# A change to a kernel

A Trainium2 kernel in Tile. Each change is traced through the code before it is run; then its result is given, and at the end why.

## The inputs

From the reference program:

~~~python
D_MODEL = 1024
BATCH = 1
SEQ = 1024
DEPTH = 1
SSM_WIDTH = D_MODEL // 2
SSM_GROUP_CH = 16
SSM_GROUPS = SSM_WIDTH // SSM_GROUP_CH
SSM_STATE = 64
SGU_WIDTH = D_MODEL // 2
SGU_HEADS = 8
SGU_HEAD_DIM = SGU_WIDTH // SGU_HEADS
SGU_CHUNK = 128
IN_WIDTH = SSM_WIDTH + 2 * SGU_WIDTH
N_GROUPS = 4
EXPERTS_PER_GROUP = 8
N_EXPERTS = N_GROUPS * EXPERTS_PER_GROUP
TOP_K = 2
D_FF_EXPERT = D_MODEL // 2
EXPERT_BLOCK = 128
RMS_EPS = 1e-6
LN_EPS = 1e-5
kernel_name = "hybrid_s5_sgu_hmoe_block"
_first_inputs = setup_inputs
_narrow_inputs = setup_inputs
~~~

## The kernel

This version passes the check below. Parts that the changes do not touch are left out, as marked.

~~~python
import math
from contextlib import ExitStack
import concourse.bass as bass
import concourse.tile as tile
from concourse import mybir
from concourse._compat import with_exitstack
from concourse.masks import make_identity
F32 = mybir.dt.float32
F32R = mybir.dt.float32r
BF16 = mybir.dt.bfloat16
I32 = mybir.dt.int32
U32 = mybir.dt.uint32
AF = mybir.ActivationFunctionType
OP = mybir.AluOpType
AX = mybir.AxisListType
PSUM = bass.MemoryType.PSUM
DRAM = bass.MemoryType.DRAM
P = 128
NT = 1024
DM = 1024
KD = DM // P
NJ = 8
CH = 128
NPAIR = 16
NSTATE = 64
HCH = 16
GB = 8
NBLK = 4
NEXP = 32
DFF = 512
KF = DFF // P
RMS_EPS = 1e-6
LN_EPS = 1e-5
N16 = 6
N4 = 25
# ... lines 36 to 43 stand in the diff
@with_exitstack
def hybrid_block(ctx: ExitStack, tc: tile.TileContext, ins, out):
    nc = tc.nc
    V, A, G, T = nc.vector, nc.scalar, nc.gpsimd, nc.tensor
    x = ins["x"][0]
    pool = ctx.enter_context(tc.tile_pool(name="sb", bufs=1))
    psum = ctx.enter_context(tc.tile_pool(name="ps", bufs=1, space=PSUM))
    dram = ctx.enter_context(tc.tile_pool(name="dr", bufs=1, space=DRAM))
    uid = [0]
    def name(base):
        uid[0] += 1
        return f"{base}_{uid[0]}"
    def k16(nm, shape, dt=F32):
        return pool.tile([P] + shape, dt, name=name(nm), tag="k16", bufs=N16)
    def k4(nm, shape, dt=F32):
        return pool.tile([P] + shape, dt, name=name(nm), tag="k4", bufs=N4)
    def const(nm, shape, dt=F32):
        return pool.tile(shape, dt, name=nm, tag=nm, bufs=1)
    def tmp(nm, shape, dt=F32, bufs=2):
        return pool.tile(shape, dt, name=name(nm), tag=nm, bufs=bufs)
    def ps_mm():
        return psum.tile([P, 512], F32, name=name("mm"), tag="mm", bufs=4)
    def ps_aux():
        return psum.tile([P, 512], F32, name=name("aux"), tag="aux", bufs=4)
    def tt(o, a, b, op, eng=V):
        eng.tensor_tensor(out=o, in0=a, in1=b, op=op)
    def stt(o, a, s, b, op0, op1, **kw):
        V.scalar_tensor_tensor(out=o, in0=a, scalar=s, in1=b, op0=op0, op1=op1, **kw)
    def ts(o, a, s1, s2=None, op0=OP.mult, op1=None, eng=V):
        if op1 is None:
            eng.tensor_scalar(out=o, in0=a, scalar1=s1, scalar2=None, op0=op0)
        else:
            eng.tensor_scalar(out=o, in0=a, scalar1=s1, scalar2=s2, op0=op0, op1=op1)
    def gtt(o, a, b, op):
        tt(o, a, b, op, G)
    def gts(o, a, s1, s2=None, op0=OP.mult, op1=None):
        ts(o, a, s1, s2, op0, op1, G)
    def act_copy(o, a):
        A.activation(out=o, in_=a, func=AF.Copy)
    def split(raw, hi, lo, eng=V):
        A.activation(out=hi, in_=raw, func=AF.Copy)
        tt(lo, raw, hi.bitcast(F32), OP.subtract, eng)
    def mm3(ps, lh, ll, rh, rl, first, last):
        T.matmul(out=ps, lhsT=lh, rhs=rh, start=first, stop=False)
        T.matmul(out=ps, lhsT=lh, rhs=rl, start=False, stop=False)
        T.matmul(out=ps, lhsT=ll, rhs=rh, start=False, stop=last)
    def rsqrt_steps(o, a, n):
        t4 = tmp("rs", [P, 4, 8])
        y, t, p, q = (t4[:, i, :n] for i in range(4))
        yi = y.bitcast(I32)
        V.tensor_scalar(out=yi, in0=a.bitcast(I32), scalar1=1, scalar2=None, op0=OP.arith_shift_right)
        ts(p, a, 0.375 * 0.140625 ** 2)
        V.tensor_scalar(out=yi, in0=yi, scalar1=-1.0, scalar2=float(0x609F76E4), op0=OP.mult, op1=OP.add)
# ... lines 97 to 111 left out
        for _ in rsqrt_steps(o, a, n):
            pass
    class Weight:
        def __init__(self, shape, sources, make=None, scale=None):
# ... lines 116 to 124 left out
        def split(self):
            if self.parts is None:
                self.load()
                if self.make:
                    self.parts = self.make()
                else:
                    self.parts = k4("wh", self.shape, F32R), k4("wl", self.shape, F32R)
                split(self.raw, *self.parts)
# ... lines 133 to 136 left out
    def cols(src, k0, nk, n0, n, make=None, scale=None):
# ... lines 138 to 167 left out
    ident = const("ident", [P, P])
    make_identity(nc, ident)
    mask16 = const("mask16", [P, HCH])
    V.tensor_reduce(out=mask16, in_=ident.rearrange("p (g h) -> p h g", h=HCH), axis=AX.X, op=OP.add)
    vrow = k4("vrow", [P])[0:64]
    rows = {}
    at = 0
    for nm, src, n in (("c", ins["c"][0], 8), ("g1", ins["norm1_g"][0], 8), ("b1", ins["b_ada"][0, 0:2 * DM], 16),
                       ("bg", ins["b_gate"][0], 16), ("bglu", ins["b_glu"][0], 4), ("lng", ins["sgu_ln_g"][0], 4),
                       ("dsk", ins["ssm_d"][0].rearrange("g h -> (g h)"), 4)):
        nc.scalar.dma_start(out=vrow[at:at + n, :], in_=src.rearrange("(k p) -> k p", p=P))
        rows[nm] = (at, n)
# ... lines 180 to 195 left out
    xt = [k4("x", [DM]) for _ in range(NJ)]
# ... lines 197 to 211 left out
    V.tensor_copy(out=vcol[:, 0:nrow], in_=vps[:, 0:nrow])
    def col(nm, i=0, n=1):
# ... lines 214 to 218 left out
    S = {}
    def ssm_params():
# ... lines 221 to 226 left out
        def sm(n=1):
# ... lines 228 to 250 left out
        def gcmul(o, a, b, n):
            m1, m2 = (spt[:, i:i + 16].rearrange("p a b -> p (a b)")[:, 0:32 * n].rearrange("p (c r n) -> p c r n", c=2, n=n)
# ... lines 253 to 277 left out
        G.tensor_copy(out=prow[:, 2, :].rearrange("r (t n) -> r t n", t=2),
                      in_=dt2[:, :, None].to_broadcast([16, 2, NSTATE]))
# ... lines 280 to 292 left out
        xth = sm(2)
# ... lines 294 to 296 left out
        V.reciprocal(out=den, in_=den)
# ... lines 298 to 322 left out
        for _ in range(2):
# ... lines 324 to 343 left out
        m1, m2 = (spt[:, i:i + 16] for i in (32, 48))
# ... lines 345 to 366 left out
        G.tensor_copy(out=ph[:, 0, :, 0], in_=cs)
# ... lines 368 to 379 left out
        for t, base, lv in ((rl, 3, 4), (rh, 7, 3)):
# ... lines 381 to 385 left out
        for nm, t in (("pw", pw), ("rv", rv), ("rh", rh), ("fb", fb), ("rl", rl)):
            S[nm] = t[:, 0], t[:, 1]
        S.update(ct=(ct_re, ct_im), cb=(cb[:, 0], cb[:, 1]), mag8=mag8)
# ... lines 389 to 402 left out
    def build_tables(b):
# ... lines 404 to 407 left out
        sb = k4("sbr", [2, 512])
# ... lines 409 to 423 left out
        ps = [ps_aux(), ps_aux()]
# ... lines 425 to 440 left out
        kp = kpf.rearrange("p (q h) -> p q h", h=HCH)
        V.memset(kp[:, 8:15, :], 0.0)
        V.tensor_copy(out=kp[:, 0:8, :], in_=kps[:, 0:P].rearrange("p (j h) -> p j h", j=8))
        stt(kp[:, 7, :], mask16, col("dsk", b), kp[:, 7, :], OP.mult, OP.add)
        yield
        ps = [ps_aux(), ps_aux()]
# ... lines 447 to 449 left out
        tv = tb[:, 1024:2048].rearrange("p (g i h) -> p g i h", g=GB, i=8)
        for hf in range(2):
# ... lines 452 to 459 left out
        sl = slice(4 * h, 4 * h + 4)
# ... lines 461 to 476 left out
    def mod_block(b):
# ... lines 478 to 485 left out
        tps = ps_aux()
# ... lines 487 to 495 left out
    def xl(k, sl):
# ... lines 497 to 518 left out
        for i, _ in enumerate(ssm_params()):
# ... lines 520 to 522 left out
        for _ in range(3):
# ... lines 524 to 529 left out
        for t_, src in ((br, ins["ssm_b_re"][0]), (bi, ins["ssm_b_im"][0])):
            for s in range(2):
                nc.sync.dma_start(out=t_[s * 64:(s + 1) * 64], in_=src.rearrange("(r t) n h -> t n r h", t=2)[s])
        for w, src in enumerate((ins["ssm_c_re"][0], ins["ssm_c_im"][0])):
# ... lines 534 to 576 left out
    def ssm(b):
        tb = tabs[b]
        ps = [ps_aux(), ps_aux()]
# ... lines 580 to 583 left out
        for hf in range(2):
            act_copy(ut[:, hf * 4:hf * 4 + 4, :].rearrange("p g c -> p (g c)"), ps[hf])
        yield
        sps = [ps_aux(), ps_aux()]
# ... lines 588 to 625 left out
        ps = [ps_aux(), ps_aux()]
# ... lines 627 to 640 left out
        ps = [ps_aux(), ps_aux()]
# ... lines 642 to 645 left out
        for hf in range(2):
# ... lines 647 to 683 left out
        G.affine_select(out=wsr, in_=wsr, pattern=[[0, 8], [-1, P]], compare_op=OP.is_ge, fill=0.0, base=0, channel_multiplier=1)
        yield
        yield
        ps = [ps_aux(), ps_aux()]
# ... lines 688 to 691 left out
        for hf in range(2):
# ... lines 693 to 695 left out
        ps = ps_aux()
# ... lines 697 to 704 left out
        sl = slice(m * P, (m + 1) * P)
# ... lines 706 to 711 left out
        V.bn_stats(out=st, in_=zv)
        mv = tmp("bmv", [P, 2])
        V.bn_aggr(out=mv, in_=st)
# ... lines 715 to 731 left out
        sl = slice(m * P, (m + 1) * P)
# ... lines 733 to 767 left out
    for ct, hf in ((0, 0), (1, 0), (0, 1), (1, 1), (2, 0), (2, 1), (3, 0), (3, 1)):
# ... lines 769 to 814 left out
    def branch_units(d):
# ... lines 816 to 837 left out
        order = [(0, 0), (1, 0), (0, 1), (1, 1)]
        for n in range(2):
            pair = order[2 * n:2 * n + 2]
# ... lines 841 to 862 left out
    rk = {}
    def mod_rows(which, eng):
        for i in which:
# ... lines 866 to 888 left out
            pss = [ps_aux(), ps_aux()]
            for h in range(2):
                hs = slice(h * 512, (h + 1) * 512)
                T.matmul(out=pss[h], lhsT=rk["onef"], rhs=hi[:, hs], start=True, stop=False)
                T.matmul(out=pss[h], lhsT=rk["onef"], rhs=lo[:, hs], start=False, stop=True)
            for h in range(2):
                hs = slice(h * 512, (h + 1) * 512)
                if i == 4:
                    stt(o[:, hs], pss[h], 1.0, n2[:, hs], OP.add, OP.mult)
                else:
                    act_copy(o[:, hs], pss[h])
            yield
            if i == 3:
                assert 4 in rowv
                yield from fold_router()
    def fold_router():
        wr, gcol = rk["wr"], rk["gcol"]
        sht = k4("sht", [KD, P])
        for i in (4, 3):
            pss = [ps_aux(), ps_aux()]
            for k in range(KD):
                T.transpose(pss[k // 4][:, k % 4 * P:(k % 4 + 1) * P], rowv[i][:, k * P:(k + 1) * P], ident)
            yield
            for h in range(2):
                if i == 4:
                    act_copy(gcol[:, 4 * h:4 * h + 4], pss[h].rearrange("p (k z) -> p k z", z=P)[:, :, 0])
                else:
                    act_copy(sht[:, 4 * h:4 * h + 4].rearrange("p k z -> p (k z)"), pss[h])
            yield
        ps = ps_aux()
        for k in range(KD):
            T.matmul(out=ps[:, 0:36], lhsT=sht[:, k], rhs=wr[:, k], start=(k == 0), stop=(k == KD - 1))
        yield
        tt(rk["cb"], rk["cb"], ps[:, 0:36], OP.add)
        tt(wr, wr, gcol[:, :, None].to_broadcast([P, KD, 36]), OP.mult)
    def bcast_row(src, nm):
        t = k4(nm, [DM])
        nc.sync.dma_start(out=t, in_=src.rearrange("(o n) -> o n", o=1).to_broadcast([P, DM]))
        return t
    ones = const("ones", [P, P], BF16)
    before = const("before", [P, P], BF16)
    cum = const("cum", [P, NEXP], BF16)
# ... lines 931 to 938 stand in the diff
        big = k4("rk", [DM])
        at = [0]
        def take(nm, shape):
            n = 1
            for v in shape:
                n *= v
            t = big[:, at[0]:at[0] + n]
            at[0] += n
            if len(shape) == 2:
                t = t.rearrange("p (a b) -> p a b", a=shape[0])
            if len(shape) == 3:
                t = t.rearrange("p (a b c) -> p a b c", a=shape[0], b=shape[1])
            rk[nm] = t
            return t
        wr = take("wr", [KD, 36])
        take("gcol", [KD])
        cb = take("cb", [36])
        iota = take("iota", [P])
        desc = take("desc", [8])
# ... lines 958 to 963 stand in the diff
                                in_=ins["w_router_expert"][0, g].rearrange("(k p) e -> p k e", p=P))
        nc.sync.dma_start(out=cb[:, 0:4], in_=ins["b_router_group"][0].rearrange("(o n) -> o n", o=1).to_broadcast([P, 4]))
        nc.sync.dma_start(out=cb[:, 4:36], in_=ins["b_router_expert"][0].rearrange("g e -> (g e)").rearrange("(o n) -> o n", o=1).to_broadcast([P, 32]))
        G.iota(iota, pattern=[[1, P]], base=0, channel_multiplier=0, allow_small_or_imprecise_dtypes=True)
        G.iota(desc, pattern=[[-1, 8]], base=8, channel_multiplier=0, allow_small_or_imprecise_dtypes=True)
        G.iota(row[:, :, :, 0], pattern=[[0, 2], [P, NJ]], base=0, channel_multiplier=1)
# ... lines 970 to 1015 stand in the diff
    retired = []
    def plan():
        whole, after, free = list(FIRST), {}, []
        m = 0
        for i in range(len(FIRST), len(order)):
            lead = max(LEAST, LEAD - (i - len(FIRST)) // PER)
            while m < i - lead:
                m += 1
                free.append(whole[m])
            free.sort()
            whole.append(free.pop())
            while i > len(FIRST) + PER * (LEAD - 4) and len(free) > 0 and free[-1]:
                retired.append((m, free.pop()))
            after.setdefault(m, []).append(i)
        return whole, after
    whole, loads_after = plan()
    raws = {}
    loaded = [0]
# ... lines 1034 to 1040 stand in the diff
    def h_load(j):
        t = k4("h", [DM])
        nc.sync.dma_start(out=t, in_=x[j * P:(j + 1) * P, :])
        hres.append(t)
    def h_store(j):
        nc.scalar.dma_start(out=hbuf[j * P:(j + 1) * P, :], in_=hres[j])
    x2s, hts = {}, {}
    nrm = const("nrm", [P, NJ, 5])
    def h_half(j, n):
        if n == 0:
            x2s[j], hts[j] = k4("xn2", [DM]), k4("ht", [KD, P])
        ns = slice(n * 512, (n + 1) * 512)
        A.activation(out=hts[j][:, 4 * n:4 * n + 4].rearrange("p k c -> p (k c)"), in_=hres[j][:, ns], func=AF.Square,
# ... lines 1054 to 1056 left out
    def norm2(j):
        ht, x2 = hts[j], x2s[j]
        tiles = next(g for g in GROUPS if j in g)
        B = len(tiles)
        def turn(hf):
            ps = ps_aux()
            for k in range(4):
                T.transpose(ps[:, k * P:(k + 1) * P], hres[j][:, (4 * hf + k) * P:(4 * hf + k + 1) * P], ident)
            o = ht[:, 4 * hf:4 * hf + 4].rearrange("p k c -> p (k c)")
            if j == NJ - 1 and hf == 0:
                V.tensor_copy(out=o, in_=ps)
            else:
                act_copy(o, ps)
        turn(0)
        ms, r = nrm[:, j, 3:4], nrm[:, j, 4:5]
        ts(nrm[:, j, 2:3], nrm[:, j, 0:1], 1.0 / DM, RMS_EPS, OP.mult, OP.add)
        stt(ms, nrm[:, j, 1:2], 1.0 / DM, nrm[:, j, 2:3], OP.mult, OP.add)
# ... lines 1074 to 1077 left out
        lps = ps_aux()
        for k in range(KD):
            T.matmul(out=lps[:, 0:36], lhsT=ht[:, k], rhs=rk["wr"][:, k], start=(k == 0), stop=(k == KD - 1))
        for hf in range(2):
            hs = slice(hf * 512, (hf + 1) * 512)
# ... lines 1083 to 1090 left out
        L = groups[tiles][:, 0:36 * B].rearrange("p (t n) -> p t n", t=B)
# ... lines 1092 to 1097 left out
    def route(tiles, L):
        B = len(tiles)
        last = tiles[-1] == NJ - 1
        rt = groups[tiles]
        at = [36 * B]
        def take(*shape):
            n = 1
            for v in shape:
                n *= v
            t = rt[:, at[0]:at[0] + n]
            at[0] += n
            assert at[0] <= DM
            if len(shape) == 2:
                t = t.rearrange("p (a b) -> p a b", a=shape[0])
            if len(shape) == 3:
                t = t.rearrange("p (a b c) -> p a b c", a=shape[0], b=shape[1])
            return t
# ... lines 1115 to 1150 left out
        tt(o2, ee, per_g(et), OP.is_equal)
        tt(mk[:, 1].rearrange("p t (g e) -> p t g e", g=4), o2, per_g(oh4), OP.mult)
        tt(mb, mk[:, 0], mk[:, 1], OP.add)
        for _ in range(WAIT.get(tiles, (1, 1))[0]):
# ... lines 1155 to 1157 left out
        pps = ps_aux()
        for t in range(B):
            o = pps[:, t * NEXP:(t + 1) * NEXP]
            T.matmul(out=o, lhsT=before, rhs=mb[:, t], start=True, stop=False)
            if t == 1:
                T.matmul(out=o, lhsT=ones, rhs=mb[:, 0], start=False, stop=False)
            T.matmul(out=o, lhsT=ones, rhs=cum, start=False, stop=True)
        sl = slice(tiles[0], tiles[-1] + 1)
        row, ids = rk["row"][:, :, sl], rk["ids"][:, sl]
        wv = row.bitcast(F32)[:, :, :, 1]
        ohr = k4("ohr", [DM])
# ... lines 1169 to 1171 left out
        ts(dn, ex, 1.0, None, OP.add)
        V.reciprocal(out=pg, in_=pg)
        V.reciprocal(out=dn, in_=dn)
        for q in range(2):
            tt(js[:, q], mk[:, q], pps[:, 0:B * NEXP].rearrange("p (t e) -> p t e", t=B), OP.mult)
        tt(wv[:, 0], dn, pg, OP.mult)
        reduce(pos, js, OP.add)
        tt(wv[:, 1], wv[:, 0], ex, OP.mult)
        pairs = [(q, t) for q in range(2) for t in range(B)]
        for q, t in pairs:
            gts(rhs[:, q, t, 0], mk[:, q, t], ids[:, t:t + 1])
            ts(oh[:, q, t], rk["iota"], pos[:, q, t:t + 1], None, OP.is_equal)
            ts(rhs[:, q, t, 1], mk[:, q, t], wv[:, q, t:t + 1], None, OP.mult)
        for _ in range(WAIT.get(tiles, (1, 1))[1]):
            yield
        tps = ps_aux()
        for i, (q, t) in enumerate(pairs):
            T.matmul(out=tps[:, 0:64], lhsT=oh[:, q, t], rhs=rhs[:, q, t].rearrange("p a e -> p (a e)"),
                     start=(i == 0), stop=(i == len(pairs) - 1))
# ... lines 1191 to 1197 stand in the diff
        def scatter():
            for q, t in pairs:
                ins_ = G.indirect_dma_start(out=table[:, :], out_offset=bass.IndirectOffsetOnAxis(ap=adi[:, q, t:t + 1], axis=0),
                                            in_=row[:, q, t], in_offset=None, bounds_check=NT * NEXP - 1, oob_is_err=False)
                for prev in scatters:
                    tc.declare_no_dep(ins_.ins, prev.ins, reason="each token and choice has its own row")
                scatters.append(ins_)
        for t in range(B):
            tt(cum, cum, mb[:, t], OP.add)
        own = k4("own", [B])
        gts(own, mb[:, :, NEXP - 1], 1.0, float(NONE), OP.add, OP.mult)
        gtt(own, own, ids, OP.add)
        G.tensor_copy(out=oidx[:, sl], in_=own)
        if tiles[-1] >= NJ - 2:
            late_rows.append(scatter)
# ... lines 1213 to 1217 left out
    def out_mm(j, n, ks):
        if ks[0] == 0:
            ops[j, n] = ps_mm()
        ns = slice(n * 512, (n + 1) * 512)
# ... lines 1222 to 1224 left out
    def out_read(j, n):
        ns = slice(n * 512, (n + 1) * 512)
        tt(hres[j][:, ns], hres[j][:, ns], ops[j, n], OP.add)
        h_half(j, n)
        if n == 1:
            h_store(j)
            side.append(norm2(j))
    def out_prep(j):
        def f():
            if j < NJ:
                merged_split(j)
                h_load(j)
                for _ in range(PRELOAD.get(j, 0)):
                    load_next()
# ... lines 1239 to 1251 left out
    for j in range(2, NJ):
        halves = [range(0, 4), range(4, KD)]
        run = [(n, range(KD)) for n in range(2)]
        if j == NJ - 2:
            run = [(n, ks) for n in range(2) for ks in halves]
        if j == NJ - 1:
            run = [(n, range(k, k + 2)) for k in range(0, KD, 2) for n in range(2)]
        for i, (n, ks) in enumerate(run):
            unit([], lambda j=j, n=n, ks=ks: out_mm(j, n, ks), (lambda j=j, n=n: out_read(j, n)) if ks[-1] == KD - 1 else None,
                 out_prep(j + 1) if i == 0 else load_next if (j, i) == (NJ - 1, LATE) else None)
    SGU = 19
    TB2 = 11
    ROWS = 21
    ROWP = 20
    starts[first_gate + ROWS] = [mod_rows([4, 3], V)]
    starts[first_gate + ROWP] = [mod_rows([2, 5], G)]
    for at_, g in ((first_gate + 3, ssm(0)), (first_gate + 7, ssm(1)), (first_gate + TB2, build_tables(2)),
                   (first_gate + TB2 + 6, build_tables(3)), (first_gate + 19, ssm(2)), (first_gate + 25, ssm(3)),
                   (first_gate + ROWS - 2, router_constants()), (first_gate + SGU, sgu_tables()), (first_zu + 2, yt_split())):
        starts.setdefault(at_, []).append(g)
    run_units(3, 1)
    for _ in range(2):
# ... lines 1274 to 1290 stand in the diff
        gf.append(g)
        G.memset(g, 0.0)
        nc.scalar.dma_start(out=g[0:1], in_=ins["norm_f_g"].rearrange("(o n) -> o n", o=1))
        yield
        hi, lo = k4("gfh", [DM], F32R), k4("gfl", [DM], F32R)
        split(g, hi, lo, G)
        yield
        for h in range(2):
            hs = slice(h * 512, (h + 1) * 512)
            ps = ps_aux()
            T.matmul(out=ps, lhsT=rk["onef"], rhs=hi[:, hs], start=True, stop=False)
            T.matmul(out=ps, lhsT=rk["onef"], rhs=lo[:, hs], start=False, stop=True)
# ... lines 1303 to 1316 stand in the diff
        for i in range(4):
            T.transpose(ps[:, i * CAP:(i + 1) * CAP], xgv[:, hf * 4 + i, :], ident[0:CAP, 0:CAP])
        ov = slice(hf * 4, hf * 4 + 4)
        split(ps[:, 0:4 * CAP], xth[:, ov].rearrange("p k c -> p (k c)"), xtl[:, ov].rearrange("p k c -> p (k c)"))
    def up_mm(ps, xth, xtl, wh, wl, q):
        for k in range(2):
            kk_ = 2 * q + k
            mm3(ps, xth[:, kk_], xtl[:, kk_], wh[:, k], wl[:, k], kk_ == 0, kk_ == KD - 1)
    def hid_silu(hp, hid):
        A.activation(out=hid, in_=hp, func=AF.Silu)
    def hid_gate(hp, wg, hid):
        stt(hid, hid, wg, hp, OP.mult, OP.mult)
    def hid_turn(hid, hth, htl):
        hv = hid.rearrange("s (p k) -> s k p", k=KF)
        ps = ps_aux()
        for k in range(KF):
            T.transpose(ps[:, k * CAP:(k + 1) * CAP], hv[:, k, :], ident[0:CAP, 0:CAP])
        split(ps[:, 0:KF * CAP], hth.rearrange("p k c -> p (k c)"), htl.rearrange("p k c -> p (k c)"))
        return hth, htl
    def down_mm(yp, hth, htl, wh, wl, k):
        for n in range(2):
            ns = slice(n * 512, (n + 1) * 512)
            mm3(yp[n], hth[:, k], htl[:, k], wh[:, 0, ns], wl[:, 0, ns], k == 0, k == KF - 1)
    def y_out(yp, yo):
# ... lines 1341 to 1349 stand in the diff
        def __getitem__(self, i):
            if i % self.n not in self.tiles:
# ... lines 1352 to 1362 stand in the diff
    def tail_loads():
        tail = [k16("tail", [4, DM]) for _ in range(2)]
        for j in range(NJ):
            hx.append(tail[j // 4][:, j % 4])
            nc.sync.dma_start(out=hx[j], in_=hbuf[j * P:(j + 1) * P, :])
    stream = [(nm, e, i) for nm, e in order for i in range(4)]
# ... lines 1369 to 1440 stand in the diff
    def sum_sq(j):
        h = hx[j]
        n = h.shape[0]
        A.activation(out=dump[0:n], in_=h, func=AF.Square, accum_out=fsq[0:n, j:j + 1])
    def scales(j, n):
        sl = slice(j, j + n)
        ts(fsq[:, sl], fsq[:, sl], 1.0 / DM, RMS_EPS, OP.mult, OP.add)
        yield
        yield from rsqrt_steps(frs[:, sl], fsq[:, sl], n)
    def put(j, eng=V):
        h = hx[j]
        n = h.shape[0]
        if eng is V:
            stt(h, h, frs[0:n, j:j + 1], gf[0][0:n], OP.mult, OP.mult)
        else:
            A.activation(out=h, in_=h, func=AF.Identity, scale=frs[0:n, j:j + 1])
            gtt(h, h, gf[0][0:n], OP.mult)
    def store(j):
        return nc.sync.dma_start(out=out[j * P:(j + 1) * P, :], in_=hx[j])
    def store_rows(j, idx):
        ins_ = G.indirect_dma_start(out=out[:, :], out_offset=bass.IndirectOffsetOnAxis(ap=idx, axis=0), in_=hx[j], in_offset=None,
                                    bounds_check=NT - 1, oob_is_err=False)
        for prev in writes:
            tc.declare_no_dep(ins_.ins, prev.ins, reason="each token's row is written once")
        if j < NJ:
            for prev in stores:
                tc.declare_no_dep(ins_.ins, prev.ins, reason="rows of another tile")
        writes.append(ins_)
    def run(steps):
        for _ in steps:
            pass
    hx.append(k4("hlast", [DM])[0:CAP])
    G.memset(fsq[:, NJ:NJ + 1], 1.0)
    last_x = xidx[0:CAP, NEXP - 1:NEXP]
    y_out(yps[NEXP - 1], yos[NEXP - 1])
# ... lines 1476 to 1479 left out
    stores.append(store(0))
    put(1, G)
    stores.append(store(1))
    sum_sq(4)
    gather(last_x, hx[NJ], hbuf)
# ... lines 1485 to 1487 left out
    stores.append(store(2))
    put(3, G)
    put(4)
    stores.append(store(4))
    stores.append(store(3))
    sum_sq(6)
    sum_sq(7)
    run(scales(5, 3))
    put(6)
    store_rows(6, oidx[:, 6:7])
    put(5, G)
    store_rows(5, oidx[:, 5:6])
    tt(hx[NJ], hx[NJ], yos[NEXP - 1], OP.add)
    sum_sq(NJ)
    put(7)
    store_rows(7, oidx[:, 7:8])
# ... lines 1504 to 1542 stand in the diff
            sum_sq(j)
        run(scales(0, NJ))
        for j in range(NJ):
            put(j)
            store(j)
_INS = ["x", "c", "w_ada", "b_ada", "norm1_g", "w_in", "w_gate", "b_gate",
        "ssm_a_re", "ssm_a_im", "ssm_b_re", "ssm_b_im", "ssm_c_re", "ssm_c_im", "ssm_d", "ssm_log_step",
        "w_glu", "b_glu", "sgu_ln_g", "sgu_ln_b", "sgu_w", "sgu_b", "w_branch_a", "w_branch_b",
        "w_out", "norm2_g", "w_router_group", "b_router_group", "w_router_expert",
        "b_router_expert", "w1", "w3", "w2", "norm_f_g"]
def kernel(**inputs):
# ... lines 1554 to 1556 left out
    from concourse import mybir as _mybir
    from concourse.bass_utils import run_bass_kernel_spmd as _run
    nc = _bacc.Bacc("TRN2", target_bir_lowering=False, num_devices=1)
    arrays, args = {}, {}
    for nm in _INS:
        a = _np.ascontiguousarray(inputs[nm])
        arrays[f"in_{nm}"] = a
        args[nm] = nc.dram_tensor(f"in_{nm}", a.shape, _mybir.dt.from_np(a.dtype), kind="ExternalInput").ap()
    out = nc.dram_tensor("out_0", (NT, DM), _mybir.dt.float32, kind="ExternalOutput").ap()
# ... lines 1566 to 1568 left out
    return r.results[0]["out_0"].reshape(1, NT, DM)
~~~

## The check

Each version is built for the chip and then run in the instruction-level simulator with its race detector on. The run must end, and the outputs must be finite and agree with the reference within bounds. A version can fail by a data race, a semaphore race, a deadlock, NaN or inf, wrong values, a read of memory that it has not written, or a refusal by the build. The simulator fills memory that was never written with NaN and refuses most reads of bytes that still belong to an earlier tile. Tile gives a tile its slot at its first write; tiles of one tag take their slots in the order in which the code first writes them, while other ready work may be reordered; a deadlock over slots is found when the kernel is built. The race detector takes semaphore waits and drains, with what follows from them, as order. Queue order serves between TensorE's matmuls and transposes, except in the row-tile case below; on another engine it does not order a compute instruction's write after an earlier compute instruction's read, whatever the distance. It also counts as data races, when nothing orders them, two engines on one PSUM bank and 32-partition quadrant, reads included; two matmuls from different row tiles of one tiling mode into one bank and quadrant; and two Pool instructions in which different Q7 cores both read or both write the same 16 partitions, the cores being counted from each operand's start partition. A wait on an engine's compute instruction covers its earlier compute instructions. Most reads of SBUF or PSUM bytes last written under another tensor's name are refused, padding included.

## Change 1, to the kernel above

~~~diff
--- before.py
+++ after.py
@@ -36,8 +36,13 @@
 NW2 = 4
 NPART = 4
 NONE = 4 * NT
-CAP = 112
-NB = -(-NT // CAP)
+CAP = 128
+HALF = 64
+NB = NT // HALF
+FIRSTS = (0, 1, 2, 3)
+LASTS = (31,)
+NLARGE = 12
+NRANK = NEXP - len(FIRSTS) - len(LASTS)
 BA, BB = 0, 2
 TWO_PI = 2.0 * math.pi
 ROUND = 12582912.0
@@ -931,8 +936,7 @@
     xidx = const("xidx", [P, NEXP], I32)
     wgt = const("wgt", [P, NEXP])
     oidx = const("oidx", [P, NJ], I32)
-    thr = const("thr", [P, NB - 1])
-    table = dram.tile([NB * CAP * NEXP, 2], I32, name="table")
+    table = dram.tile([NT * NEXP, 2], I32, name="table")
     hbuf = dram.tile([NT, DM], F32, name="hbuf")
     xrows = dram.tile([NT, DM], F32, name="xrows")
     def router_constants():
@@ -958,6 +962,13 @@
         ids = take("ids", [NJ])
         row = rk["row"] = take("row", [2, NJ, 2]).bitcast(I32)
         tab = take("tab", [2, NEXP])
+        kb = take("kb", [NEXP])
+        eqm = take("eqm", [NEXP])
+        iotab = take("iotab", [2 * NEXP])
+        ecol = take("ecol", [1])
+        hfcol = take("hfcol", [1])
+        for nm, shape in (("key", [NEXP]), ("cmp", [NEXP]), ("kcol", [1]), ("rcol", [1]), ("lcol", [2]), ("m2", [2 * NEXP])):
+            take(nm, shape)
         nc.sync.dma_start(out=wr[:, :, 0:4], in_=ins["w_router_group"][0].rearrange("(k p) g -> p k g", p=P))
         for g in range(4):
             nc.sync.dma_start(out=wr[:, :, 4 + 8 * g:12 + 8 * g],
@@ -970,46 +981,104 @@
         G.iota(ids, pattern=[[P, NJ]], base=-NONE, channel_multiplier=1, allow_small_or_imprecise_dtypes=True)
         G.memset(tab[:, 0], float(NONE))
         G.memset(tab[:, 1], 0.0)
+        G.iota(kb, pattern=[[-1, NEXP]], base=0, channel_multiplier=0, allow_small_or_imprecise_dtypes=True)
+        for e in FIRSTS + LASTS:
+            gts(kb[:, e:e + 1], kb[:, e:e + 1], -1.0e5, None, OP.add)
+        gtt(eqm[0:64], ident[0:64, 0:NEXP], ident[0:64, NEXP:2 * NEXP], OP.add)
+        G.memset(iotab, -1.0)
+        for q in range(2):
+            G.iota(iotab[32 * q:32 * q + 32, NEXP * q:NEXP * (q + 1)], pattern=[[1, NEXP]], base=0, channel_multiplier=0,
+                   allow_small_or_imprecise_dtypes=True)
+            G.memset(hfcol[HALF * q:HALF * (q + 1)], float(q))
+        G.iota(ecol, pattern=[[0, 1]], base=0, channel_multiplier=1, allow_small_or_imprecise_dtypes=True)
         V.memset(ones, 1.0)
         rk["onef"] = tmp("wide", [P, P], F32R, bufs=1)
         act_copy(rk["onef"], ones)
         G.affine_select(out=before, in_=ones, pattern=[[1, P]], compare_op=OP.is_gt, fill=0.0, base=0, channel_multiplier=-1)
         V.memset(cum, 0.0)
-        gts(thr, iota[:, 0:NB - 1], float(CAP), float(CAP), OP.mult, OP.add)
-        empty = k4("empty", [NB * CAP * NEXP * 2 // P], I32)
+        empty = k4("empty", [NT * NEXP * 2 // P], I32)
         G.memset(empty, 0)
         G.memset(empty.rearrange("p (a w) -> p a w", w=2)[:, :, 0], NONE)
         nc.gpsimd.dma_start(out=table.rearrange("(p a) w -> p (a w)", p=P), in_=empty)
         yield
+    SLOTS = [("L", e, None) for e in FIRSTS]
+    n_l = n_s = 0
+    for i in range(NRANK):
+        if (i + 1) * NLARGE // NRANK > n_l:
+            SLOTS.append(("L", None, n_l))
+            n_l += 1
+        else:
+            SLOTS.append(("S", None, NLARGE + n_s))
+            n_s += 1
+    SLOTS += [("L", e, None) for e in LASTS]
+    assert len(SLOTS) == NEXP and n_l == NLARGE
+    sm = {}
+    def small_tables():
+        t = tmp("w2", [P, 512], bufs=NW2)
+        sm["tabt"] = t[0:64, 0:256]
+        for i, nm in enumerate(("xl", "xs", "wl", "ws", "inv", "stf", "sti")):
+            v = t[:, 256 + NEXP * i:256 + NEXP * (i + 1)]
+            if nm in ("xl", "xs", "inv", "sti"):
+                v = v.bitcast(I32)
+            sm[nm] = v[0:1] if nm in ("inv", "stf", "sti") else v
+    def is_l(e):
+        return SLOTS[e][0] == "L"
+    def x_index(e):
+        kind, own, r = SLOTS[e]
+        return xidx[:, own:own + 1] if own is not None else sm["xl" if kind == "L" else "xs"][:, r:r + 1]
+    def x_weight(e):
+        kind, own, r = SLOTS[e]
+        return wgt[:, own:own + 1] if own is not None else sm["wl" if kind == "L" else "ws"][:, r:r + 1]
+    eregs = {}
+    def expert_of(e):
+        own, r = SLOTS[e][1:]
+        if own is not None:
+            return own
+        if e not in eregs:
+            v = nc.values_load(sm["inv"][:, r:r + 1], engines=(mybir.EngineType.SP,), min_val=0, max_val=NEXP - 1,
+                               skip_runtime_bounds_check_because="the number of an expert, from the chip's own ranking")
+            eregs[e] = bass.ds(v, 1)
+        return eregs[e]
     def w_of(nm, e):
         w = ins[nm][0]
         return w[e] if isinstance(e, int) else w[e].rearrange("o a n -> (o a) n")
     WSH = {"w1": (8, 512), "w3": (8, 512), "w2": (4, 1024)}
     LASTCUT = 12
     rest = []
-    def w_load(nm, e, q=nc.sync, whole=True, later=None):
+    def w_load(nm, e, q=nc.sync, whole=True, later=None, small=False, key=None):
         k, n = WSH[nm]
-        src = w_of(nm, e).rearrange("(p k) n -> p k n", k=k)
         kp = k // 4
+        if small:
+            src = w_of(nm, e).rearrange("(h p k) n -> p h k n", h=2, k=k // 2)
+        else:
+            src = w_of(nm, e).rearrange("(p k) n -> p k n", k=k)
+        def fetch(t, k0, k1, q):
+            if small and k1 - k0 == k:
+                q.dma_start(out=t.rearrange("p (h k) n -> p h k n", h=2), in_=src)
+            elif small:
+                h = k0 // (k // 2)
+                q.dma_start(out=t, in_=src[:, h, k0 - h * k // 2:k1 - h * k // 2])
+            else:
+                q.dma_start(out=t, in_=src[:, k0:k1])
         if whole:
             t = k16("wexp", [k, n])
-            cut = 2 if later else 4 if (nm, e) in order[-LASTCUT:] else 1
+            cut = 2 if later else 4 if key in order[-LASTCUT:] else 1
             for i in range(cut):
                 part = slice(k * i // cut, k * (i + 1) // cut)
                 if later and i:
-                    rest.append(lambda part=part: later.dma_start(out=t[:, part], in_=src[:, part]))
+                    rest.append(lambda part=part: fetch(t[:, part], part.start, part.stop, later))
                 else:
-                    q.dma_start(out=t[:, part], in_=src[:, part])
+                    fetch(t[:, part], part.start, part.stop, q)
             return [t[:, kp * i:kp * (i + 1)] for i in range(4)]
         ts_ = []
         for i in range(4):
             t = k4("wexq", [kp, n])
-            q.dma_start(out=t, in_=src[:, kp * i:kp * (i + 1)])
+            fetch(t, kp * i, kp * (i + 1), q)
             ts_.append(t)
         return ts_
     order = [("w1", 0), ("w3", 0)]
     for e in range(1, NEXP):
-        order += [("w1", e), ("w2", e - 1), ("w3", e)]
+        order += [("w1", e), ("w3", e), ("w2", e - 1)] if e < NEXP - 1 else [("w1", e), ("w2", e - 1), ("w3", e)]
     order.append(("w2", NEXP - 1))
     FIRST = (False, True, False, True, False, True, True, True, True)
     LEAD, LEAST, PER = 8, 4, 6
@@ -1034,7 +1103,7 @@
     def load_next(q=nc.sync, later=None):
         if loaded[0] < len(order):
             key = order[loaded[0]]
-            raws[key] = w_load(*key, q, whole[loaded[0]], later)
+            raws[key] = w_load(key[0], expert_of(key[1]), q, whole[loaded[0]], later, not is_l(key[1]), key)
             loaded[0] += 1
     hres = []
     scatters = []
@@ -1191,7 +1260,9 @@
         tab = rk["tab"]
         tv = tps[:, 0:64].rearrange("p (a e) -> p a e", a=2)
         for o, a in ((xidx, 0), (wgt, 1)):
-            tt(o if last else tab[:, a], tab[:, a], tv[:, a], OP.add)
+            if last:
+                tt(o, tab[:, a], tv[:, a], OP.add)
+        tt(tab, tab, tv, OP.add)
         tt(js, mk, rk["iota"][:, None, None, 0:NEXP].to_broadcast([P, 2, B, NEXP]), OP.mult)
         reduce(eid, js, OP.add)
         stt(adi, pos, float(NEXP), eid, OP.mult, OP.add)
@@ -1274,17 +1345,54 @@
         load_next()
     while side:
         pump()
-    cnt = const("cnt", [P, NEXP])
+    cnt = const("cnt", [1, 2, NEXP])
     def overflow():
-        over = tmp("w2", [P, 512], bufs=NW2)[:, 0:NEXP * (NB - 1)].rearrange("p (e b) -> p e b", e=NEXP)
         cps_ = ps_aux()
         T.matmul(out=cps_[:, 0:NEXP], lhsT=ones, rhs=cum, start=True, stop=True)
-        V.tensor_copy(out=cnt, in_=cps_[:, 0:NEXP])
-        tt(over, cnt[:, :, None].to_broadcast([P, NEXP, NB - 1]), thr[:, None, :].to_broadcast([P, NEXP, NB - 1]), OP.is_gt)
-        V.tensor_reduce(out=cnt, in_=over, axis=AX.X, op=OP.add)
-        ts(nxi[:, 0:NEXP], cnt, 1.0, None, OP.add)
-        V.tensor_reduce(out=anyo, in_=cnt, axis=AX.X, op=OP.max)
-        ts(nxi[:, NEXP:NEXP + 1], anyo, 1.0, None, OP.min)
+        ci = cnt[:, 0].bitcast(I32)
+        ts(ci, cps_[0:1, 0:NEXP], float(HALF - 1), None, OP.add)
+        V.tensor_scalar(out=ci, in0=ci, scalar1=HALF.bit_length() - 1, scalar2=None, op0=OP.arith_shift_right)
+        V.tensor_copy(out=cnt[:, 1], in_=ci)
+        tt(cnt[:, 1], cnt[:, 1], sm["stf"], OP.max)
+        V.tensor_copy(out=nxi[:, 0:NEXP], in_=cnt[:, 1])
+        tt(cnt[:, 1], cnt[:, 1], sm["stf"], OP.subtract)
+        V.tensor_reduce(out=anyo[0:1], in_=cnt[:, 1], axis=AX.X, op=OP.max)
+        ts(nxi[:, NEXP:NEXP + 1], anyo[0:1], 1.0, None, OP.min)
+    def ranking():
+        key, cmp_, m2 = rk["key"][0:64], rk["cmp"][0:64], rk["m2"][0:64]
+        kcol, rcol, lcol = rk["kcol"][0:64], rk["rcol"][0:64], rk["lcol"][0:64]
+        cps_ = ps_aux()
+        T.matmul(out=cps_[:, 0:NEXP], lhsT=ones, rhs=cum, start=True, stop=True)
+        tps = ps_aux()
+        T.transpose(tps[0:64, 0:P], rk["tab"].rearrange("p a e -> p (a e)"), ident)
+        yield
+        stt(key, cps_[0:64, 0:NEXP], 32.0, rk["kb"][0:64], OP.mult, OP.add)
+        tt(cmp_, key, rk["eqm"][0:64], OP.mult)
+        V.tensor_reduce(out=kcol, in_=cmp_, axis=AX.X, op=OP.add)
+        ts(cmp_, key, kcol, None, OP.is_gt)
+        V.tensor_reduce(out=rcol, in_=cmp_, axis=AX.X, op=OP.add)
+        ts(m2, rk["iotab"][0:64], rcol, None, OP.is_equal)
+        ts(lcol[:, 0:1], rcol, float(NRANK), None, OP.is_ge)
+        stt(lcol[:, 0:1], rcol, float(NLARGE), lcol[:, 0:1], OP.is_lt, OP.add)
+        tabt = sm["tabt"]
+        for o in range(0, P, HALF):
+            act_copy(tabt[:, P + o:P + o + HALF], tps[0:64, 0:HALF])
+        act_copy(tabt[:, 0:P], tps[0:64, 0:P])
+        yield
+        sps = ps_aux()
+        for i in range(2):
+            T.matmul(out=sps[:, 64 * i:64 * i + 64], lhsT=tabt[:, P * i:P * (i + 1)], rhs=m2, start=True, stop=True)
+        T.matmul(out=sps[0:1, 128:160], lhsT=rk["ecol"][0:32], rhs=m2[0:32, 0:NEXP], start=True, stop=True)
+        T.matmul(out=sps[0:1, 160:192], lhsT=lcol[0:32, 0:1], rhs=ident[0:32, 0:32], start=True, stop=True)
+        yield
+        V.tensor_copy(out=sm["inv"], in_=sps[0:1, 128:160])
+        V.tensor_copy(out=sm["xl"], in_=sps[:, 0:32])
+        ts(sm["xs"], sps[:, 64:96], 2.0, rk["hfcol"], OP.mult, OP.add)
+        V.tensor_copy(out=sm["wl"], in_=sps[:, 32:64])
+        V.tensor_copy(out=sm["ws"], in_=sps[:, 96:128])
+        ts(sm["stf"], sps[0:1, 160:192], 1.0, None, OP.add)
+        V.tensor_copy(out=sm["sti"], in_=sm["stf"])
+        yield
     gf = []
     def gf_steps():
         g = k4("gf", [DM])
@@ -1303,14 +1411,20 @@
             act_copy(g[:, hs], ps)
         yield
     late = gf_steps()
-    nxi = const("nxi", [P, NEXP + 1], I32)
+    nxi = const("nxi", [1, NEXP + 1], I32)
     anyo = const("anyo", [P, 1])
     gt2 = rowv[5]
+    xrows_h = xrows.rearrange("t (h c) -> (t h) c", h=2)
+    hbuf_h = hbuf.rearrange("t (h c) -> (t h) c", h=2)
     def gather(xi, xg, rows=xrows):
-        G.memset(xg, 0.0)
         G.indirect_dma_start(out=xg, out_offset=None, in_=rows[:, :],
                              in_offset=bass.IndirectOffsetOnAxis(ap=xi, axis=0),
-                             bounds_check=NT - 1, oob_is_err=False)
+                             bounds_check=rows.shape[0] - 1, oob_is_err=False)
+    def x_fetch(e):
+        if is_l(e):
+            gather(x_index(e), xgs[e])
+        else:
+            gather(x_index(e), xgs[e][:, 0:512], xrows_h)
     def x_turn(xg, xth, xtl, hf):
         xgv = xg.rearrange("s (p k) -> s k p", k=KD)
         ps = ps_aux()
@@ -1341,9 +1455,36 @@
         for n in range(2):
             ns = slice(n * 512, (n + 1) * 512)
             tt(yo[:, ns], yp[n], gt2[0:CAP, ns], OP.mult)
-    def y_add(yi, yo):
-        G.indirect_dma_start(out=hbuf[:, :], out_offset=bass.IndirectOffsetOnAxis(ap=yi, axis=0), in_=yo, in_offset=None,
-                             bounds_check=NT - 1, oob_is_err=False, compute_op=OP.add)
+    def y_add(yi, yo, rows=hbuf):
+        G.indirect_dma_start(out=rows[:, :], out_offset=bass.IndirectOffsetOnAxis(ap=yi, axis=0), in_=yo, in_offset=None,
+                             bounds_check=rows.shape[0] - 1, oob_is_err=False, compute_op=OP.add)
+    def x_turn_s(xg, xt):
+        xgv = xg.rearrange("s (p k) -> s k p", k=KD // 2)
+        ps = ps_aux()
+        for k in range(KD // 2):
+            T.transpose(ps[:, k * P:(k + 1) * P], xgv[:, k, :], ident)
+        V.tensor_copy(out=xt.rearrange("p k c -> p (k c)"), in_=ps)
+    def halves(ps, xt, w, kt, nk, n):
+        h, k = divmod(kt, nk // 2)
+        for g in range(2):
+            sl = slice(HALF * g, HALF * (g + 1))
+            T.matmul(out=ps[sl, 0:n], lhsT=xt[:, k, HALF * h:HALF * (h + 1)], rhs=w[:, n * g:n * (g + 1)],
+                     start=(kt == 0), stop=(kt == nk - 1), tile_position=(0, HALF * g))
+    def up_s(ps, xt, w, q):
+        for k in range(2):
+            halves(ps, xt, w[:, k], 2 * q + k, KD, 256)
+    def down_s(ps, ht, w, q):
+        halves(ps, ht, w[:, 0], q, KF, 512)
+    def hid_turn_s(hid, ht):
+        hv = hid.rearrange("s (p k) -> s k p", k=KF // 2)
+        ps = ps_aux()
+        for k in range(KF // 2):
+            T.transpose(ps[:, k * P:(k + 1) * P], hv[:, k, :], ident)
+        act_copy(ht.rearrange("p k c -> p (k c)"), ps[:, 0:256])
+    def y_out_s(yp, yo):
+        for g in range(2):
+            sl = slice(HALF * g, HALF * (g + 1))
+            tt(yo[sl], yp[sl], gt2[sl, 512 * g:512 * (g + 1)], OP.mult)
     class Ring:
         def __init__(self, n, make):
             self.n, self.make, self.tiles = n, make, {}
@@ -1352,11 +1493,17 @@
                 self.tiles[i % self.n] = self.make()
             return self.tiles[i % self.n]
     xgs = Ring(2, lambda: k4("xg", [DM])[0:CAP])
-    xps = Ring(2, lambda: (k4("xth", [KD, CAP], F32R), k4("xtl", [KD, CAP], F32R)))
+    xps = k4("xth", [KD, CAP], F32R), k4("xtl", [KD, CAP], F32R)
     wps = Ring(NPART, lambda: (k4("ewh", [DM], F32R), k4("ewl", [DM], F32R)))
     yos = Ring(2, lambda: k4("yo", [DM])[0:CAP])
+    xsr = []
+    def x_small(e):
+        if not xsr:
+            xsr.extend((k4("xs", [2, KD // 2, P]), k4("hts", [KF // 2, P])))
+        return xsr[0][:, e % 2]
     hidt = tmp("w2", [P, 512], bufs=NW2)[0:CAP]
     htp = tuple(tmp("w2", [P, KF, CAP], F32R, bufs=NW2) for _ in range(2))
+    hid_s = hidt[:, 0:256]
     def as_piece(nm, pair):
         return tuple(t.rearrange("p (k n) -> p k n", k=WSH[nm][0] // 4) for t in pair)
     hx = []
@@ -1369,72 +1516,105 @@
     n_all = len(stream)
     BREAKS = (n_all - 8 + BA, n_all - 4 + BB, n_all)
     ON_POOL = range(n_all - 4, n_all - 4 + BB)
+    AHEAD = 8
     parts = {}
     done = [0]
-    def split_to(n):
+    def split_to(at, n):
         while done[0] < min(n, len(stream)):
             nm, e, i = stream[done[0]]
-            parts[done[0]] = as_piece(nm, wps[done[0]])
-            split(raws[nm, e][i], *parts[done[0]], G if done[0] in ON_POOL else V)
-            if i == 3:
-                for _ in loads_after.get(done[0] // 4, []):
-                    load_next()
+            if is_l(e):
+                if sum(k >= at for k in parts) == NPART:
+                    break
+                parts[done[0]] = as_piece(nm, wps[len(parts)])
+                split(raws[nm, e][i], *parts[done[0]], G if done[0] in ON_POOL else V)
             done[0] += 1
     xt_, hps, yps, hts_ = {}, {}, {}, {}
-    def x_begin(e):
-        xt_[e] = xps[e]
-    def after(nm, e, i):
+    def x_ready(e):
+        if is_l(e):
+            xt_[e] = xps
+            for hf in range(2):
+                x_turn(xgs[e], *xt_[e], hf)
+        else:
+            xt_[e] = x_small(e)
+            x_turn_s(xgs[e][:, 0:512], xt_[e])
+    def h_turn(e):
+        if is_l(e):
+            hts_[e] = hid_turn(hidt, *htp)
+        else:
+            hid_turn_s(hid_s, xsr[1])
+    def after(at, nm, e, i):
         if nm == "w1" and i == 1 and e > 0:
-            hts_[e - 1] = hid_turn(hidt, *htp)
-        if nm == "w3" and i == 0 and e + 1 < NEXP:
-            x_begin(e + 1)
-            for hf in range(2):
-                x_turn(xgs[e + 1], *xt_[e + 1], hf)
-        if nm == "w3" and i == 1 and e + 3 < NEXP:
-            gather(xidx[0:CAP, e + 3:e + 4], xgs[e + 3])
+            h_turn(e - 1)
+        n = {("w3", 0, 3): 1, ("w2", e, 0): e + 2}.get((nm, e, i), NEXP)
+        if n < NEXP:
+            x_ready(n)
+            if n + 2 < NEXP:
+                x_fetch(n + 2)
         if nm == "w3" and i == 3:
-            hid_gate(hps[e][1], wgt[0:CAP, e:e + 1], hidt)
+            if is_l(e):
+                hid_gate(hps[e][1], x_weight(e)[0:CAP], hidt)
+            else:
+                hid_gate(hps[e][1][:, 0:256], x_weight(e), hid_s)
             if e == NEXP - 1:
-                hts_[e] = hid_turn(hidt, *htp)
+                h_turn(e)
         if nm == "w1" and i == 3:
-            hid_silu(hps[e][0], hidt)
+            if is_l(e):
+                hid_silu(hps[e][0], hidt)
+            else:
+                hid_silu(hps[e][0][:, 0:256], hid_s)
         if nm == "w3" and i == 2 and e == NEXP - 4:
             overflow()
         if (nm, i) == ("w1", 2) and e == NEXP - 8 or i == 2 and nm != "w1" and e == NEXP - 4:
             next(late)
         if nm == "w2" and i == 3:
             if e < NEXP - 1:
-                y_out(yps[e], yos[e])
-                y_add(xidx[0:CAP, e:e + 1], yos[e])
+                if is_l(e):
+                    y_out(yps[e], yos[e])
+                    y_add(x_index(e), yos[e])
+                else:
+                    y_out_s(yps[e], yos[e][:, 0:512])
+                    y_add(x_index(e), yos[e][:, 0:512], hbuf_h)
+        if at < 4:
+            next(ranks, None)
+        if i == 3:
+            for _ in loads_after.get(at // 4, []):
+                load_next()
         if (nm, e, i) == ("w3", NEXP - 1, 1):
             assert loaded[0] == len(order)
             tail_loads()
     for e in range(2):
-        gather(xidx[0:CAP, e:e + 1], xgs[e])
+        G.memset(xgs[e], 0.0)
+        x_fetch(e)
     for f in rest:
         f()
     load_next(nc.gpsimd)
     assert loaded[0] == len(FIRST)
-    split_to(NPART - 1)
-    x_begin(0)
-    for hf in range(2):
-        x_turn(xgs[0], *xt_[0], hf)
-    gather(xidx[0:CAP, 2:3], xgs[0])
+    split_to(0, NPART - 1)
+    x_ready(0)
+    x_fetch(2)
     for f in late_rows:
         f()
+    small_tables()
+    ranks = ranking()
     for at, (nm, e, i) in enumerate(stream):
-        split_to(min(at + NPART, *(b for b in BREAKS if b > at)))
+        split_to(at, min(at + AHEAD, *(b for b in BREAKS if b > at)))
         if nm == "w2":
             if i == 0:
-                yps[e] = [ps_mm()[0:CAP], ps_mm()[0:CAP]]
-            down_mm(yps[e], *hts_[e], *parts[at], i)
+                yps[e] = [ps_mm(), ps_mm()] if is_l(e) else ps_mm()
+            if is_l(e):
+                down_mm(yps[e], *hts_[e], *parts[at], i)
+            else:
+                down_s(yps[e], xsr[1], raws[nm, e][i], i)
         else:
             if i == 0:
                 if nm == "w1":
                     hps[e] = []
-                hps[e].append(ps_mm()[0:CAP])
-            up_mm(hps[e][-1], *xt_[e], *parts[at], i)
-        after(nm, e, i)
+                hps[e].append(ps_mm())
+            if is_l(e):
+                up_mm(hps[e][-1], *xt_[e], *parts[at], i)
+            else:
+                up_s(hps[e][-1], xt_[e], raws[nm, e][i], i)
+        after(at, nm, e, i)
     fsq, frs = (nrm.rearrange("p j i -> p (j i)")[:, i * 16:i * 16 + NJ + 1] for i in range(2))
     dump = k4("dump", [DM])
     writes, stores = [], []
@@ -1504,39 +1684,41 @@
     run(scales(NJ, 1))
     put(NJ)
     store_rows(NJ, last_x)
-    tview = table.rearrange("(b p e) w -> b p e w", p=CAP, e=NEXP)
+    tview = table.rearrange("(b p e) w -> b p e w", p=HALF, e=NEXP)
     why = "worked out on the chip from a count between 0 and 1024"
     n_any = nc.values_load(nxi[0:1, NEXP:NEXP + 1], min_val=0, max_val=1, skip_runtime_bounds_check_because=why)
     with tc.For_i(0, n_any, 1):
         y_add(xidx[0:CAP, NEXP - 1:NEXP], yos[NEXP - 1])
         with tc.For_i(0, NEXP, 1) as e:
+            n_0 = nc.values_load(sm["sti"][:, bass.ds(e, 1)], min_val=1, max_val=2, skip_runtime_bounds_check_because=why)
             n_b = nc.values_load(nxi[0:1, bass.ds(e, 1)], min_val=1, max_val=NB, skip_runtime_bounds_check_because=why)
-            with tc.For_i(1, n_b, 1) as b:
-                tcol = tmp("tcol", [CAP, 2], I32, bufs=1)
-                nc.sync.dma_start(out=tcol, in_=tview[bass.ds(b, 1), :, bass.ds(e, 1), :].rearrange("b p e w -> p (b e w)"))
-                xi = tmp("xi", [CAP, 1], I32, bufs=1)
-                V.tensor_copy(out=xi, in_=tcol[:, 0:1])
-                wx = {nm: w_load(nm, bass.ds(e, 1)) for nm in ("w1", "w3", "w2")}
-                gather(xi, xgs[0])
-                for hf in range(2):
-                    x_turn(xgs[0], *xps[0], hf)
+            with tc.For_i(n_0, n_b, 1) as b:
+                tcol = tmp("tcol", [P, 2], I32, bufs=1)
+                for h in range(2):
+                    nc.sync.dma_start(out=tcol[HALF * h:HALF * (h + 1)],
+                                      in_=tview[bass.ds(b, 1), :, bass.ds(e, 1), :].rearrange("b p e w -> p (b e w)"))
+                xi = tmp("xi", [P, 1], I32, bufs=1)
+                hf = tmp("hf", [P, 1], bufs=1)
+                for h in range(2):
+                    V.memset(hf[HALF * h:HALF * (h + 1)], float(h))
+                ts(xi, tcol[:, 0:1], 2.0, hf, OP.mult, OP.add)
+                wx = {nm: w_load(nm, bass.ds(e, 1), small=True) for nm in ("w1", "w3", "w2")}
+                xg, xt, yo = xgs[0][:, 0:512], x_small(0), yos[0][:, 0:512]
+                gather(xi, xg, xrows_h)
+                x_turn_s(xg, xt)
                 hp = []
                 for nm in ("w1", "w3"):
-                    hp.append(ps_mm()[0:CAP])
+                    hp.append(ps_mm())
                     for q in range(4):
-                        pair = as_piece(nm, wps[q])
-                        split(wx[nm][q], *pair)
-                        up_mm(hp[-1], *xps[0], *pair, q)
-                hid_silu(hp[0], hidt)
-                hid_gate(hp[1], tcol.bitcast(F32)[:, 1:2], hidt)
-                hid_turn(hidt, *htp)
-                yp = [ps_mm()[0:CAP], ps_mm()[0:CAP]]
+                        up_s(hp[-1], xt, wx[nm][q], q)
+                hid_silu(hp[0][:, 0:256], hid_s)
+                hid_gate(hp[1][:, 0:256], tcol.bitcast(F32)[:, 1:2], hid_s)
+                hid_turn_s(hid_s, xsr[1])
+                yp = ps_mm()
                 for k in range(KF):
-                    pair = as_piece("w2", wps[k])
-                    split(wx["w2"][k], *pair)
-                    down_mm(yp, *htp, *pair, k)
-                y_out(yp, yos[0])
-                y_add(xi, yos[0])
+                    down_s(yp, xsr[1], wx["w2"][k], k)
+                y_out_s(yp, yo)
+                y_add(xi, yo, hbuf_h)
         for j in range(NJ):
             nc.sync.dma_start(out=hx[j], in_=hbuf[j * P:(j + 1) * P, :])
         for j in range(NJ):
~~~

### Trace

1. The hunks in order:
   - Constants: CAP 112→128, HALF=64, NB=16, 4+1 fixed experts, 27 ranked.
   - `table` has 32768 rows and `thr` goes.
   - `rk` takes kb, eqm, iotab, ecol, hfcol, key, cmp, kcol, rcol, lcol, m2.
   - SLOTS, `small_tables` (tag w2), `expert_of` (SP registers); `w_load` gets a half layout; `order` puts w3 before w2.
   - `route` always updates `tab`; `overflow` is rewritten; `ranking` is new.
   - `gather` loses `G.memset(xg, 0.0)`; the small-expert helpers use column tiles.
   - One xps pair, xsr, split lookahead 8, new `after`, xgs memset once, new overflow loop.

2. Does `rk` still fit 1024 floats? 288+8+36+128+8+8+32+64 = 572. Adding 32+32+64+1+1+32+32+1+1+2+64 gives 834. It fits.

3. Ranking values. `eqm` is 1 at p=e and p=e+32, so kcol is the key of expert p%32. Keys are 32·count−e, distinct and exact in fp32, and the −1e5 sends the five fixed experts to ranks 27..31. m2 rows 0..31 mark columns 0..31, and rows 32..63 mark columns 32..63. Hence `tabt.T @ m2` gives indices in columns 0:32 and weights in 32:64. Every byte read is written first: iotab by memset and iota, hfcol by two memsets, tabt rows 0..63 by `act_copy`. The K=64 and K=32 matmuls into `sps` all start at row 0 and are not different row tiles of one mode.

4. Is `inv` written before `expert_of` loads it? `next(ranks)` runs at stream positions 0..3, with four yields, so the tables are written at 3. The first nine loads are experts 0..3. Load 9 comes after position 7 (m=1) and is w3 of expert 3; load 11, w1 of expert 4, comes at m=3. The order holds, and those loads go on sync, the engine of the register.

5. Small layout. Slot s=64h+c holds half h of token c, with d = 512h+4p+k. The weight view `(h p k) n -> p h k n` has the same d. `halves` writes partitions 64g..64g+63 with K=128; the two column tiles write disjoint quadrants of a bank, and each start clears only its own quadrants. For w2, hidden = 256h+2p+k on both sides. `xs` = 2·idx+h, so NONE gives 8192 or 8193, above 2047, and is skipped. For w_load quarters, k0=0,2,4,6 gives h=0,0,1,1. The layout agrees.

6. Buffer reuse. x_ready(e+1) comes at w2 of e−1, after w3 of e, so one xps pair is enough. h_turn(e) comes in w1 of e+1, after w2 of e−1, so one htp/hts is enough. At position 0 the k4 tiles in view are 9 raw quarters, 2 xg, 8 wps, 2 xps, gt2 and rk: 23 of 25. Later xsr's two tiles replace the second xps pair. For w2 there are small tables, hidt and two htp: 4 of 4. `split_to` stops at four live parts, always after reaching `at`. No cycle appears.

7. The overflow arithmetic. (count+63)>>6 is the number of 64-blocks; stf is 2 for large and 1 for small; NB=16 covers 1024. `tview` is 16·64·32 rows, matching `table`. `empty` is 512 words a partition. These agree.

8. Who now zeroes a gather's destination? Out-of-range indices are skipped (`oob_is_err=False`), so unfilled slots keep what was there. For xgs, `G.memset(xgs[e], 0.0)` writes all 1024 columns of both tiles before the first fetch. Later fetches leave finite rows of the same tile, with weight 0 and an index that `y_add` skips. That closes xgs, including the overflow loop, which reuses xgs[0].

9. The other caller of `gather` is the tail: `hx.append(k4("hlast", [DM])[0:CAP])`, then `gather(last_x, hx[NJ], hbuf)`. Here hlast is a new k4 tile. The printed lines between are `G.memset(fsq[:, NJ:NJ + 1], 1.0)`, y_out, put, store and sum_sq; none writes hx[NJ]. Before the change, the memset inside `gather` was the first write of the whole tile. Now the indirect DMA is.

10. How many rows does it fill? `last_x` is xidx column 31 over 128 slots, with 4096 in empty ones. With 1024 tokens and two choices, the mean count over 32 experts is 64; expert 31 would need at least 128 tokens to fill every row. With about 64, rows from about 64 to 127 are skipped, since 4096 > 1023.

11. Those rows are then read: `tt(hx[NJ], hx[NJ], yos[NEXP - 1], OP.add)` reads all 128 partitions, and `sum_sq(NJ)` follows. hlast's slot comes from the k4 tag, whose 25 slots earlier weight and work tiles have used, so the unfilled rows still belong to an earlier tile. Lines 1476–1479 and 1485–1487 are not printed and nothing is claimed for them; the earlier version needed no other memset there.

12. Remaining: `y_add` through `hbuf_h` and `hbuf` touches one DRAM tile, which Tile orders. The three `next(late)` calls match the three yields.

13. Weighing: the ranking, halves and slots hold. The fault is the removed memset for `hlast`, reached on every schedule unless expert 31 has at least 128 tokens. The forecast is a refused read of stale bytes at the final add into hx[NJ]. The stale values might be finite and the rows' stores skipped, but the read itself should be refused first.

Verdict before the run: it reads memory that it has not written, or goes out of bounds (chance of passing: 8 in 100).

### Result

The version passed the check. It also gave the right result on a Trainium2 chip.

## Why change 1 passed

A near version deadlocked:

~~~text
DeadlockException: Deadlock detected!
Tile yo_800_6051 (needed by I-6052, InstTensorTensor from kernel.py::74) is waiting for a slot of tag 'k4' of pool 'sb' (bufs=25); all of that tag's slots are held by ewh_754_5658, ewh_756_5662, ewh_758_5666, ewh_765_5702, ewl_755_5659, ewl_757_5663, ewl_759_5667, ewl_766_5703, macc_369_2783, small_764_5701, wexq_780_5862, wexq_781_5864, wexq_782_5866, wexq_783_5868, wexq_791_5966, wexq_792_5968, wexq_793_5970, wexq_794_5972, xg_751_5645, xg_752_5650, xth_760_5670, xth_773_5775, xtl_761_5671, xtl_774_5776, yo_786_5904.
[cut]
~~~

From that version to this one (the hunks that bear on the fault; 7 others are left out):

~~~diff
--- before.py
+++ after.py
@@ -1016,13 +1014,12 @@
     assert len(SLOTS) == NEXP and n_l == NLARGE
     sm = {}
-    def small_tiles():
-        t = k4("small", [DM])
-        sm["hid"], sm["ht"] = t[:, 0:256], t[:, 256:512].rearrange("p (k c) -> p k c", k=KF // 2)
+    def small_tables():
+        t = tmp("w2", [P, 512], bufs=NW2)
+        sm["tabt"] = t[0:64, 0:256]
         for i, nm in enumerate(("xl", "xs", "wl", "ws", "inv", "stf", "sti")):
-            sm[nm] = t[:, 512 + NEXP * i:512 + NEXP * (i + 1)]
+            v = t[:, 256 + NEXP * i:256 + NEXP * (i + 1)]
             if nm in ("xl", "xs", "inv", "sti"):
-                sm[nm] = sm[nm].bitcast(I32)
-            if nm in ("inv", "stf", "sti"):
-                sm[nm] = sm[nm][0:1]
+                v = v.bitcast(I32)
+            sm[nm] = v[0:1] if nm in ("inv", "stf", "sti") else v
     def is_l(e):
         return SLOTS[e][0] == "L"
@@ -1082,5 +1079,5 @@
     order = [("w1", 0), ("w3", 0)]
     for e in range(1, NEXP):
-        order += [("w1", e), ("w2", e - 1), ("w3", e)]
+        order += [("w1", e), ("w3", e), ("w2", e - 1)] if e < NEXP - 1 else [("w1", e), ("w2", e - 1), ("w3", e)]
     order.append(("w2", NEXP - 1))
     FIRST = (False, True, False, True, False, True, True, True, True)
@@ -1378,5 +1375,5 @@
         ts(lcol[:, 0:1], rcol, float(NRANK), None, OP.is_ge)
         stt(lcol[:, 0:1], rcol, float(NLARGE), lcol[:, 0:1], OP.is_lt, OP.add)
-        tabt = tmp("w2", [P, 512], bufs=NW2)[0:64, 0:256]
+        tabt = sm["tabt"]
         for o in range(0, P, HALF):
             act_copy(tabt[:, P + o:P + o + HALF], tps[0:64, 0:HALF])
@@ -1497,5 +1494,5 @@
             return self.tiles[i % self.n]
     xgs = Ring(2, lambda: k4("xg", [DM])[0:CAP])
-    xps = Ring(2, lambda: (k4("xth", [KD, CAP], F32R), k4("xtl", [KD, CAP], F32R)))
+    xps = k4("xth", [KD, CAP], F32R), k4("xtl", [KD, CAP], F32R)
     wps = Ring(NPART, lambda: (k4("ewh", [DM], F32R), k4("ewl", [DM], F32R)))
     yos = Ring(2, lambda: k4("yo", [DM])[0:CAP])
@@ -1503,8 +1500,9 @@
     def x_small(e):
         if not xsr:
-            xsr.append(k4("xs", [2, KD // 2, P]))
+            xsr.extend((k4("xs", [2, KD // 2, P]), k4("hts", [KF // 2, P])))
         return xsr[0][:, e % 2]
     hidt = tmp("w2", [P, 512], bufs=NW2)[0:CAP]
     htp = tuple(tmp("w2", [P, KF, CAP], F32R, bufs=NW2) for _ in range(2))
+    hid_s = hidt[:, 0:256]
     def as_piece(nm, pair):
         return tuple(t.rearrange("p (k n) -> p k n", k=WSH[nm][0] // 4) for t in pair)
@@ -1534,5 +1532,5 @@
     def x_ready(e):
         if is_l(e):
-            xt_[e] = xps[e]
+            xt_[e] = xps
             for hf in range(2):
                 x_turn(xgs[e], *xt_[e], hf)
@@ -1544,17 +1542,18 @@
             hts_[e] = hid_turn(hidt, *htp)
         else:
-            hid_turn_s(sm["hid"], sm["ht"])
+            hid_turn_s(hid_s, xsr[1])
     def after(at, nm, e, i):
         if nm == "w1" and i == 1 and e > 0:
             h_turn(e - 1)
-        if nm == "w3" and i == 0 and e + 1 < NEXP:
-            x_ready(e + 1)
-        if nm == "w3" and i == 1 and e + 3 < NEXP:
-            x_fetch(e + 3)
+        n = {("w3", 0, 3): 1, ("w2", e, 0): e + 2}.get((nm, e, i), NEXP)
+        if n < NEXP:
+            x_ready(n)
+            if n + 2 < NEXP:
+                x_fetch(n + 2)
         if nm == "w3" and i == 3:
             if is_l(e):
                 hid_gate(hps[e][1], x_weight(e)[0:CAP], hidt)
             else:
-                hid_gate(hps[e][1][:, 0:256], x_weight(e), sm["hid"])
+                hid_gate(hps[e][1][:, 0:256], x_weight(e), hid_s)
             if e == NEXP - 1:
                 h_turn(e)
~~~

The tightest place is tag `k4` with 25 slots. The near version's message lists all 25: 4 `ewh`, 4 `ewl`, 2 `xth`, 2 `xtl`, 2 `xg`, 1 `yo`, 8 `wexq`, `small` and `macc`. The second `yo` was the 26th. Likely the later `wexq` tiles free only after weight pieces that the code issues behind that `yo`; the message names holders, not the waits.

The passing version drops three holders. `xps = k4("xth", [KD, CAP], F32R), k4("xtl", [KD, CAP], F32R)` makes one pair, and `small_tables` takes `tmp("w2", ...)`. On that message's list this leaves 22, so the second `yo` makes 23 and `xs` with `hts` 25.

One pair is safe because w3 of an expert, the last one apart, now precedes w2 of the one before: `x_ready(n)` at `("w2", e, 0)` refills for e+2 after w3 of e+1 has read. Tag `w2` holds the tables, `hidt` and two `htp`: four of `NW2 = 4`, with `tabt` inside the tables.

The rule, from the task and the message: a tile waits for a slot at its first write, and the build refuses a cycle.

Unfilled rows of `hlast` do not reach the output: each row's work stays in its partition, and index 4096 exceeds `bounds_check=NT - 1`.

The trace in hindsight. Steps 11 and 13 went wrong; what step 9 reads from the code and the arithmetic of step 10 stand. Steps 11 and 13 took rows that `gather(last_x, hx[NJ], hbuf)` skips to be refused as another tile's bytes at `tt(hx[NJ], hx[NJ], yos[NEXP - 1], OP.add)`. Two things were assumed: that expert 31 has fewer than 128 tokens, and that the simulator leaves skipped rows under their former owner. The run shows no refusal but not which assumption failed, and lines between are left out, so that mechanism stays open. The printed `store_rows(NJ, last_x)` with its bounds check shows that such rows are not stored.

Step 6 reached the right "no cycle" on a thin count. Its 23 at position 0 (9+2+8+2+1+1) adds up, with the tile of `gt2` likely the message's `macc`, but both `yo` tiles come later and were not counted; the slot of `rk` must free after `ranking`. Recounted for later, 8 `wps`, 2 `xg`, 2 `xps`, 2 `yo`, `gt2`, `xs` and `hts` make 17, leaving 8 of 25 for weight quarters and, near the end, for `gf`, `gfh` and `gfl` of `gf_steps`. No earlier step computed this.

To carry over. When a change adds long-lived tiles to a tag shared with prefetched weights, count the slots at the first write of every ring member, not only at loop entry. Before predicting a refused read of rows that a bounds-checked gather skips, check whether the checker counts the destination as written, and whether those rows are ever stored.
